# A change to a kernel

A Trainium2 kernel in raw Bass. Each change is traced through the code before it is run; then its result is given, and at the end why.

## The inputs

From the reference program:

~~~python
D_MODEL = 1024
BATCH = 1
SEQ = 512
DEPTH = 2
N_EVEN = (DEPTH + 1) // 2
N_ODD = DEPTH // 2
MLA_HEADS = 8
MLA_Q_RANK = 384
MLA_KV_RANK = 256
MLA_NOPE = 64
MLA_ROPE = 32
MLA_V = 64
MLA_QK = MLA_NOPE + MLA_ROPE
Q_BLOCK = 128
RET_HEADS = 8
RET_DK = 64
RET_DV = 64
RET_CHUNK = 128
RET_DECAY_BASE = 5.0
GLA_HEADS = 4
GLA_DK = 128
GLA_DV = 256
GLA_GATE_RANK = 16
GLA_TAU = 16.0
GLA_CHUNK = 64
D_FF = 2816
CONV_W = 3
ROPE_THETA = 10000.0
EPS = 1e-6
EVEN_SPLIT = (MLA_Q_RANK, MLA_KV_RANK, MLA_ROPE,
              RET_HEADS * RET_DK, RET_HEADS * RET_DK, RET_HEADS * RET_DV, RET_HEADS * RET_DV)
EVEN_IN = MLA_Q_RANK + MLA_KV_RANK + MLA_ROPE + 2 * RET_HEADS * RET_DK + 2 * RET_HEADS * RET_DV
EVEN_OUT = MLA_HEADS * MLA_V + RET_HEADS * RET_DV
ODD_SPLIT = (GLA_HEADS * GLA_DK, GLA_HEADS * GLA_DK, GLA_HEADS * GLA_DV, GLA_HEADS * GLA_DV,
             GLA_GATE_RANK, GLA_GATE_RANK)
ODD_OUT = GLA_HEADS * GLA_DV
D_MIX = D_MODEL
FOX_HEADS = 8
N_GROUPS = 4
def setup_inputs(seed=0):
    out = dict(first_inputs(seed))
    for name, value in second_inputs(seed + 1).items():
        if name != "x":
            out[name + "_2"] = value
    return out
def setup_inputs(seed=0):
    import zlib
    import numpy as np
    out = dict(_drawn_inputs(seed))
    spreads = {}
    factors = {'mla_q_norm': 8.0,
     'mla_kv_norm': 8.0,
     'mla_q_head_norm': 8.0,
     'mla_k_head_norm': 8.0,
     'ret_out_norm': 13.175,
     'gla_b_gate_fwd': 2.996,
     'gla_b_gate_bwd': 3.142,
     'gla_out_norm': 12.255,
     'ffn_conv_b': 2.75,
     's5_a_re_2': 64.0,
     's5_a_im_2': 31.928,
     's5_log_dt_2': 36.304,
     's5_b_re_2': 45.888,
     's5_b_im_2': 49.872,
     's5_c_re_2': 48.296,
     's5_c_im_2': 51.496,
     's5_b_glu_2': 200.0,
     'mlstm_conv_b_2': 48.455,
     'mlstm_i_bias_2': 64.0,
     'moe_b_group_2': 27.109,
     'moe_b_expert_2': 27.149,
     'ffn_norm': 4.205}
    for name, (base, spread) in spreads.items():
        noise = np.random.default_rng([zlib.crc32(name.encode()), seed]).standard_normal(out[name].shape)
        drawn = base * np.exp(spread * noise) if base else spread * noise
        out[name] = jnp.asarray(drawn.astype(out[name].dtype))
    for name, factor in factors.items():
        out[name] = (out[name] * factor).astype(out[name].dtype)
    return out
~~~

## The kernel

This version passes the check below. Parts that the changes do not touch are left out, as marked.

~~~python
from contextlib import ExitStack
import numpy as np
import concourse.bass as bass
from concourse import mybir
ALU = mybir.AluOpType
ACT = mybir.ActivationFunctionType
F32 = mybir.dt.float32
F16 = mybir.dt.float16
U32 = mybir.dt.uint32
I32 = mybir.dt.int32
AX = mybir.AxisListType.X
MUL, ADD, SUB, MAX, MIN = ALU.mult, ALU.add, ALU.subtract, ALU.max, ALU.min
S = 512
D = 1024
KT = 8
# ... lines 16 to 69 left out
    def up(self, *event):
        self.n += 1
        self.at[event] = self.n
        return self.sem, 1
# ... lines 74 to 79 left out
    def past(self, *event):
        return self.sem, self.at[event]
# ... lines 82 to 84 left out
    def past(self, *event):
        return self.sem, 0
# ... lines 87 to 94 left out
    def wait_ge(self, sem, value):
        if self.seen.get(id(sem), 0) < value:
            self.seen[id(sem)] = value
            self.e.wait_ge(sem, value)
class Parts:
    def __init__(self, hi, lo, inv, sig, tag, inv_at, hi_sig=None):
        self.hi, self.lo, self.inv, self.sig, self.tag, self.inv_at = hi, lo, inv, sig, tag, inv_at
# ... lines 102 to 106 left out
class Kernel:
# ... lines 108 to 121 left out
        self.PB = [ctx.enter_context(nc.psum_tensor(f"PB{i}", [128, S], F32)) for i in range(8)]
# ... lines 123 to 125 left out
        self.wide8 = self.wide.rearrange("p (t s) -> p t s", t=8)
# ... lines 127 to 144 left out
    def t(self, i, p0=0, p1=128):
        return self.T[p0:p1, i, :]
# ... lines 147 to 149 left out
    def cst(self, name, p=128, a=0, n=None):
        c, w = CST[name]
        n = w if n is None else n
        return self.csts[0:p, c + a:c + a + n]
# ... lines 154 to 160 left out
        lo = [self.WS[:, j, 1, n * q:n * q + n] for q in range(4)]
# ... lines 162 to 210 left out
def dve_scale(k, e, w, i):
    if i >= len(CHUNKS):
        return
    _, ar, tot, s, inv, tmp = k.split_cols(i)
# ... lines 215 to 231 left out
    _, raw, hi, lo = k.quarters(i)
# ... lines 233 to 251 left out
def dve_tile_scale(k, e, w, name, t, act):
    i, _ = place(name, t)
    _, _, _, _, inv, _ = k.split_cols(i)
# ... lines 255 to 371 left out
        e.scalar_tensor_tensor(lo[i], src, k.sc[:, 40:41], hi[i], MUL, SUB).then_inc(*v.up("lo", tag, i))
# ... lines 373 to 410 left out
def dve_added(k, e, w, stage, then, t):
    v, a = k.s(f"dve_{stage}"), k.s(f"act_{stage}")
    i = t - 1
    if then in ("rms", "mean") and 1 <= i < ADDED:
# ... lines 415 to 421 left out
        first = k.x[0] if then == "mean" and i == 1 else src[0]
# ... lines 423 to 483 left out
def even0_tiles(k):
    class At:
# ... lines 486 to 506 left out
        rows = [k.flat(22 + 2 * j, 24 + 2 * j, 768) for j in range(4)]
        kT, v, qT = [k.t(i) for i in range(8)], [k.t(8 + i) for i in range(4)], [k.t(34 + i) for i in range(8)]
        prob = [[k.wide8[:, 3 * u + i, :] for i in range(3)] for u in range(2)]
        probT = [[k.t(17), k.t(18)], [k.t(20), k.t(21)]]
# ... lines 511 to 521 left out
def even0_pe(k, e, w):
    m, p, a, v, g = even0_tiles(k), k.s("pe_even0"), k.s("act_even0"), k.s("dve_even0"), k.s("pool_even0")
    PB = k.PB
# ... lines 525 to 567 left out
    def value(s):
        j, i = s % 4, s // 4
        for u in range(2):
            w.wait_ge(*v.past("weigh", 2 * i + u, j))
        if s == 0:
            w.wait_ge(*a.past("rstd", "cq"))
        if i >= 2 and j == 0:
            w.wait_ge(*a.past("ret_out", i - 2))
        for u in range(2):
            h = 2 * i + u
            e.matmul(PB[4 + i % 2][64 * u:64 * u + 64, :], m.rv[j][:, 64 * h:64 * h + 64], m.st[2 * (s % 2) + u], start=j == 0,
                     stop=j == 3, skip_group_check=True).then_inc(*p.up("ret_value", h, j))
# ... lines 580 to 714 left out
def even0_act(k, e, w):
    m, p, a, v, g = even0_tiles(k), k.s("pe_even0"), k.s("act_even0"), k.s("dve_even0"), k.s("pool_even0")
    PB, H = k.PB, k.h
# ... lines 718 to 830 left out
    def prob(n, u):
# ... lines 832 to 908 left out
def even0_dve(k, e, w):
    m, p, a, v, g = even0_tiles(k), k.s("pe_even0"), k.s("act_even0"), k.s("dve_even0"), k.s("pool_even0")
    PB, H = k.PB, k.h
# ... lines 912 to 917 left out
        e.scalar_tensor_tensor(k.as_lo[i], m.h0[i], k.sc[:, 64:65], k.as_hi[i], MUL, SUB).then_inc(*v.up("lo", "norm", i))
# ... lines 919 to 1089 left out
    def share(n, u):
        w.wait_ge(*a.past("prob", n, u))
        e.reciprocal(m.den[u][n % 2], m.den[u][n % 2]).then_inc(*v.up("inv", n, u))
        w.wait_ge(*v.now())
        e.tensor_scalar(m.prob[u][n % 3], m.prob[u][n % 3], m.den[u][n % 2], None, MUL).then_inc(*v.up("share", n, u))
# ... lines 1095 to 1098 left out
        e.tensor_copy(m.probT[1][n % 2], PB[1][:, :]).then_inc(*v.up("turn", n))
# ... lines 1100 to 1145 left out
def ffn_at(k, layer):
    class At:
        stage, before = f"ffn{layer}", ("even0", "odd0")[layer]
        up, down = f"w_up{layer}", f"w_down{layer}"
# ... lines 1150 to 1153 left out
        s, inv = (k.sc[:, 40:41], k.sc[:, 88:89]), (k.sc[:, 41:42], k.sc[:, 89:90])
        hi = [k.t(i).bitcast(F16)[:, 0:S] for i in range(FF)]
        lo = [k.t(i).bitcast(F16)[:, S:2 * S] for i in range(FF)]
# ... lines 1157 to 1168 left out
def s5_pe(k, e, w, t):
# ... lines 1170 to 1182 left out
    if t == S5_KERN:
        w.wait_ge(*v.past("s5_out", 3))
        w.wait_ge(*a.past("s5_turn", 0))
        for c in range(4):
            for z in range(2):
                for q in range(4):
                    st = 32 * (4 * c + q)
                    out = k.PB[4][32 * q:32 * q + 32, 128 * c:128 * c + 128].rearrange("p (j o) -> p j o", j=4)
                    x = e.matmul(out, z5.bb[z][:, st:st + 32], z5.out4[z][:, :, st:st + 32], start=z == 0, stop=z == 1,
                                 skip_group_check=True)
# ... lines 1193 to 1397 left out
def ffn_act(k, e, w, layer):
# ... lines 1399 to 1409 left out
    def hi(i):
        g = int(i >= EARLY)
        w.wait_ge(*v.past("inv", "hid", g))
# ... lines 1413 to 1439 left out
def ffn_dve(k, e, w, layer):
# ... lines 1441 to 1449 left out
    def total(g):
        a0, a1 = ((0, EARLY), (EARLY, FF))[g]
        w.wait_ge(*k.s("act_junk").past(m.stage, "hid", a1 - 1))
        if g:
            w.wait_ge(*v.past("inv", "hid", 0))
# ... lines 1455 to 1460 left out
        e.scalar_tensor_tensor(m.lo[i], m.hid[i], m.s[int(i >= EARLY)], m.hi[i], MUL, SUB).then_inc(*v.up("lo", "hid", i))
# ... lines 1462 to 1501 left out
def dve_down(k, e, w, m):
    v = k.s(f"dve_{m.stage}")
    for t in range(8):
        dve_ahead(k, e, w, m.down, t, m.parts)
        i, out = place(m.down, t)[0], k.x[t]
        _, _, _, _, inv, _ = k.split_cols(i)
        late = k.sc[:, 36 + i % 4:37 + i % 4]
        w.wait_ge(*v.past("inv", "hid", 1))
        e.tensor_tensor(late, inv, m.inv[1], MUL).then_inc(*v.up("late", t))
# ... lines 1511 to 1538 left out
        hi, lo = [x.bitcast(F16)[:, 0:S] for x in gr], [x.bitcast(F16)[:, S:2 * S] for x in gr]
# ... lines 1540 to 1546 left out
def gla_state_past(h, n):
    back = 1 if h < 2 else 2
# ... lines 1549 to 1551 left out
    return k.PB[b[0 if q in (1, 2) else 1]][:, 256 * (q // 2):256 * (q // 2) + 256]
# ... lines 1553 to 1571 left out
def odd0_pe(k, e, w):
    m, p, a, v, g = odd0_at(k), k.s("pe_odd0"), k.s("act_odd0"), k.s("dve_odd0"), k.s("pool_odd0")
    PB = k.PB
# ... lines 1575 to 1635 left out
    def state(h, n):
        for d in range(2):
# ... lines 1638 to 1640 left out
            elif (h, n) == (2, 1):
                w.wait_ge(*v.past("inv", "mix"))
# ... lines 1643 to 1645 left out
        for d in range(2):
            c = n if d == 0 else 7 - n
            r0, q = 64 * (c % 2), c // 2
            e.matmul(PB[gla_state(h, n, d)][:, 0:256], m.kc[h][d][r0:r0 + 64, 128 * q:128 * q + 128],
                     m.gv[r0:r0 + 64, q, 256 * h:256 * h + 256], start=True, stop=True, skip_group_check=True).then_inc(
                *p.up("state", h, n, d))
    def inter(h, n):
# ... lines 1653 to 1655 left out
        for d in range(2):
            c = n if d == 0 else 7 - n
            r0, q = 64 * (c % 2), c // 2
            e.matmul(gla_out(k, h, q)[r0:r0 + 64, :], m.qb[h][d][:, 64 * c:64 * c + 64], m.sst[d][(n + 1) % 2], start=False,
                     stop=False, skip_group_check=True).then_inc(*p.up("inter", h, n, d))
    def back(h):
        w.wait_ge(*a.past("on", h, 3))
        for i in range(2):
            for q in range(4):
                o = 256 * q + 128 * i
                x = e.transpose(gla_back(k, h, i)[:, 128 * q:128 * q + 128], m.on[:, o:o + 128], k.cst("ident"))
            x.then_inc(*p.up("back", h, i))
    for h in range(4):
        intra(h)
        for n in range(8):
# ... lines 1671 to 1677 left out
            if (h, n) == (1, 6):
# ... lines 1679 to 1681 left out
                e.matmul(PB[0][:, 0:1], k.cst("ones"), k.small[:, 288:289], start=True, stop=True).then_inc(*p.up("bound"))
# ... lines 1683 to 1711 left out
def odd0_act(k, e, w):
    m, p, a, v, g = odd0_at(k), k.s("pe_odd0"), k.s("act_odd0"), k.s("dve_odd0"), k.s("pool_odd0")
    PB, H = k.PB, k.h
# ... lines 1715 to 1717 left out
    def gate(h, s, d):
# ... lines 1719 to 1747 left out
        if s == 7:
            w.wait_ge(*p.past("T", h, d))
            e.activation(m.kc[h][d], PB[tb][:, :], ACT.Copy).then_inc(*a.up("kdn", h, d))
# ... lines 1751 to 1776 left out
    def normed_rows(h):
# ... lines 1778 to 1782 left out
        if h:
            w.wait_ge(*p.past("back", h - 1, 1))
        for q in range(4):
            e.activation(m.on[:, 256 * q:256 * q + 256], gla_out(k, h, q), ACT.Copy, scale=m.ss[h % 2][:, q:q + 1]).then_inc(
# ... lines 1787 to 1791 left out
    def head_hi(h):
        w.wait_ge(*v.past("inv", "mix"))
# ... lines 1794 to 1813 left out
def odd0_dve(k, e, w):
    m, p, a, v, g = odd0_at(k), k.s("pe_odd0"), k.s("act_odd0"), k.s("dve_odd0"), k.s("pool_odd0")
    PB, H = k.PB, k.h
# ... lines 1817 to 1863 left out
    def head_out(h, i):
        w.wait_ge(*p.past("back", h, i))
# ... lines 1866 to 1873 left out
        e.scalar_tensor_tensor(m.lo[i], H[i], k.sc[:, 40:41], m.hi[i], MUL, SUB).then_inc(*v.up("lo", "mix", i))
    for h in range(4):
        for n in range(8):
# ... lines 1877 to 1899 left out
            if (h, n) == (1, 7):
# ... lines 1901 to 1903 left out
                scale_of(e, w, v, k.small[:, 289:290], 19, k.sc[:, 40:41], k.sc[:, 41:42], k.small[:, 290:291], "inv", "mix")
# ... lines 1905 to 1957 left out
def pe_layernorm(k, e, w, layer):
# ... lines 1959 to 1965 left out
    for i in range(KT):
        w.wait_ge(*a.past("ln_square", i))
        e.matmul(k.PB[1][:, :], k.cst("ones"), k.t(36 + i % 2), start=i == 0, stop=i == KT - 1).then_inc(*p.up("ln_sum", i))
    for n in range(2):
        for j in range(4):
            x = e.matmul(k.PB[7][32 * j:32 * j + 32, :], m.gwr[:, 4 * n + j, :], k.x[4 * n + j], start=n == 0, stop=n == 1,
                         skip_group_check=True)
# ... lines 1973 to 1977 left out
def act_layernorm(k, e, w, layer):
# ... lines 1979 to 1981 left out
    e.activation(k.t(39), k.PB[3][:, :], ACT.Copy, scale=1.0 / D).then_inc(*a.up("ln_mean"))
# ... lines 1983 to 1989 left out
def dve_layernorm(k, e, w, layer):
# ... lines 1991 to 1993 left out
    e.tensor_reduce(m.fold, k.cst("ident").rearrange("p (j e) -> p e j", j=4), AX, ADD).then_inc(*v.up("fold"))
# ... lines 1995 to 2005 left out
def pool_layernorm(k, e, w, layer, *done):
    m, stage = moe_at(k, layer), MIXER[layer]
    a, v, p, g = (k.s(f"{n}_{stage}") for n in ("act", "dve", "pe", "pool"))
    for event in done:
        w.wait_ge(*event)
    row = 2 * layer
    e.dma_start(k.T[:, 47, 0:160], k.ins[f"w_route{layer}"]).then_inc(*k.s("in_route").dma(layer))
    e.iota(m.slot.bitcast(I32), [[1, S]], base=0, channel_multiplier=0).then_inc(*g.up("slot_int"))
    w.wait_ge(*g.now())
    e.tensor_copy(m.slot, m.slot.bitcast(I32)).then_inc(*g.up("slot"))
    e.iota(m.num.bitcast(I32), [[1, NE]], base=0, channel_multiplier=0).then_inc(*g.up("num_int"))
    e.iota(m.tok.bitcast(I32), [[128, 4]], base=0, channel_multiplier=1).then_inc(*g.up("tok_int"))
    e.memset(m.fresh, 1.0).then_inc(*g.up("fresh", 0))
    e.memset(m.fresh64, 1.0).then_inc(*g.up("fresh", 1))
    e.memset(m.one16, 1.0).then_inc(*g.up("one16"))
    e.memset(m.gwr, 0.0).then_inc(*g.up("gain_route_zero"))
    e.memset(m.xT[0][0:64, :], 0.0).then_inc(*g.up("zero"))
    w.wait_ge(*g.now())
    e.tensor_copy(m.num, m.num.bitcast(I32)).then_inc(*g.up("num_copy"))
    e.tensor_copy(m.tok, m.tok.bitcast(I32)).then_inc(*g.up("tok"))
    e.memset(by4(m.fresh)[:, :, 0:1], 0.0).then_inc(*g.up("fresh", 2))
    e.memset(by4(m.fresh64)[:, :, 0:1], 0.0).then_inc(*g.up("fresh", 3))
    w.wait_ge(*g.now())
    e.tensor_scalar(m.tok16, m.tok, -2048.0, None, ADD).then_inc(*g.up("tok16"))
    e.tensor_scalar(m.own, m.num, 64.0, -1.0, MUL, ADD).then_inc(*g.up("own"))
    e.dma_start(k.out_d[layer][64 * NU - 64:64 * NU, :], m.xT[0][0:64, :]).then_inc(*k.s("out_zero").dma(layer))
    w.wait_ge(*k.s("in_route").past(layer))
    e.tensor_tensor(m.gwr[:, :, 0:20], m.wr, k.col("lng", 8 * row, n=8).unsqueeze(2).to_broadcast([128, 8, 20]), MUL).then_inc(
        *g.up("gain_route"))
    w.wait_ge(*a.past("ln_rstd"))
    w.wait_ge(*p.past("parts"))
    for i in range(4, KT):
        e.tensor_tensor(k.x[i], k.x[i], k.t(38), MUL).then_inc(*g.up("ln_scale", i))
def even1_at(k):
    class At:
        fq, fk = [k.t(i) for i in range(4)], [k.t(4 + i) for i in range(4)]
        vv = [k.t(8 + i) for i in range(4)]
        u = [k.t(i) for i in range(16, 20)]
        cum, c, t2, one = (k.t(i, 0, 8) for i in (20, 26, 27, 41))
# ... lines 2045 to 2052 stand in the diff
        mix = k.h
        s, undo = [k.sc[:, 88 + i:89 + i] for i in range(2)], [k.sc[:, 90 + i:91 + i] for i in range(2)]
        sums, totals, tmp = (k.small[:, a:a + 2] for a in (288, 290, 292))
        hi = [k.t(i).bitcast(F16)[:, 0:S] for i in (36, 37, 39)] + k.as_hi[3:]
        lo = [k.t(i).bitcast(F16)[:, S:2 * S] for i in (36, 37, 39)] + k.as_lo[3:]
    sig = k.s("dve_even1")
    At.glu = Parts(k.as_hi, k.as_lo, At.undo[0], sig, "y", sig.past("inv", "mix"))
    At.parts = Parts(At.hi, At.lo, At.undo[1], sig, "mix", sig.past("inv", "mix"))
    return At
def s5_at(k):
    class At:
# ... lines 2064 to 2075 left out
        kern = k.t(39)
        turn = [(k.t(21), k.t(22)), (k.t(28), k.t(33)), (k.t(12), k.t(13)), (k.t(23), k.t(40))]
# ... lines 2078 to 2089 stand in the diff
    n = 4 * h + i - 3
    return (n // 4, n % 4) if n >= 0 else None
# ... lines 2092 to 2097 left out
def even1_sp(k, e, w):
# ... lines 2099 to 2103 left out
    for h in range(8):
# ... lines 2105 to 2109 left out
        j, r = h % 2, slice(64 * (h % 2), 64 * (h % 2) + 64)
# ... lines 2111 to 2113 left out
        e.dma_start(m.kT[j][0:64, :], m.fk[h // 2][r, :]).then_inc(*k.s(f"in_head{j}").dma(h, "k"))
        e.dma_start(m.kT[j][64:65, :], m.cum[h:h + 1, :]).then_inc(*k.s(f"in_head{j}").dma(h))
# ... lines 2116 to 2122 stand in the diff
def even1_pe(k, e, w):
    m, z5 = even1_at(k), s5_at(k)
    p, a, v, g = k.s("pe_even1"), k.s("act_even1"), k.s("dve_even1"), k.s("pool_even1")
    PB = k.PB
# ... lines 2127 to 2136 left out
    def drive(z):
        if z:
            for q in range(4):
                w.wait_ge(*(v if q % 2 else a).past("s5_x", 0, q))
# ... lines 2141 to 2143 left out
        for c in range(4):
            for s in range(4):
                for q in range(4):
                    rows = slice(32 * q, 32 * q + 32)
                    x = e.matmul(PB[4 + q][:, 128 * c:128 * c + 128], z5.driveT[z][s][rows, 128 * c:128 * c + 128],
                                 m.u[c][rows, 128 * s:128 * s + 128], start=s == 0, stop=s == 3)
        x.then_inc(*p.up("s5_x", z))
# ... lines 2151 to 2159 left out
    def score(h, i):
        b, n = PB[fox_score_bank(h, i)], 128 * i + 128
        w.wait_ge(*k.s(f"in_head{h % 2}").past(h))
        if fox_score_past(h, i):
            w.wait_ge(*a.past("prob", *fox_score_past(h, i)))
        else:
            w.wait_ge(*a.past("rows", 3))
        e.matmul(b[:, 0:n], m.qT[h % 2][0:65, 128 * i:n], m.kT[h % 2][0:65, 0:n], start=True, stop=False, skip_group_check=True)
# ... lines 2168 to 2199 stand in the diff
            for q in range(4):
                rows = slice(32 * q, 32 * q + 32)
                o = 128 * c + 32 * j
                e.matmul(PB[7][rows, 128 * j:S], z5.kern[rows, o:o + 32], m.u[c][rows, 0:S - 128 * j], start=j == 0, stop=False,
                         skip_group_check=True)
        for t in range(4):
            for z in range(2):
                for q in range(4):
                    rows, st = slice(32 * q, 32 * q + 32), 32 * (4 * c + q)
                    w.wait_ge(*v.past("s5_state", q))
                    x = e.matmul(PB[7][rows, 128 * t + 1:128 * t + 128], z5.out[z][t + 1][:, st:st + 32],
                                 z5.w[z][q][:, 128 * c:128 * c + 127], start=False, stop=t == 3 and z == 1, skip_group_check=True)
        x.then_inc(*p.up("observe", c))
    def gate(t):
        if t == 3:
            w.wait_ge(*a.past("glu_gate", 0))
        else:
            w.wait_ge(*v.past("y", 3))
            w.wait_ge(*a.past("prob", 7, 3))
        pe_tile(k, e, w, "w_glu", t, m.glu, PB[GLU_BANKS[t]][:, :], t == 0)
# ... lines 2220 to 2255 stand in the diff
            e.matmul(bank, wh[:, q, c, :], act.lo[c], start=False, stop=False)
            x = e.matmul(bank, wl[:, q, c, :], act.hi[c], start=False, stop=n == KT - 1)
# ... lines 2258 to 2262 left out
def even1_act(k, e, w):
    m, z5 = even1_at(k), s5_at(k)
    p, a, v, g = k.s("pe_even1"), k.s("act_even1"), k.s("dve_even1"), k.s("pool_even1")
    PB = k.PB
# ... lines 2267 to 2275 left out
    def s5_x(z):
        for q in (0, 2):
            w.wait_ge(*p.past("s5_x", z))
            e.activation(z5.w[z][q], PB[4 + q][:, :], ACT.Copy).then_inc(*a.up("s5_x", z, q))
    def grow(i):
        w.wait_ge(*v.past("lo", "x", KT - 1))
        w.wait_ge(*p.past("fox_f"))
        for j in (i, i + 1):
            e.activation(k.x[j], k.x[j], ACT.Copy, scale=ALPHA).then_inc(*a.up("grow", j))
# ... lines 2285 to 2294 left out
    s5_x(0)
    for t in range(4, 8):
# ... lines 2297 to 2300 left out
        if t == 4:
            s5_x(1)
# ... lines 2303 to 2311 left out
    for q in range(4):
        act_ahead(k, e, w, "w_in_even_2", 12 + q)
        sc = act_evac(k, e, w, "w_in_even_2", 12, q)
        e.activation(m.vv[q], PB[q][:, :], ACT.Identity, scale=sc).then_inc(*a.up("rows", q))
        act_square(k, e, w, out, q)
        if q:
            w.wait_ge(*a.past("rows", q - 1))
            act_square_sum(k, e, w, 3 + q, m.vv[q - 1], "even1", "v", q - 1)
    def prob(h, i):
# ... lines 2321 to 2324 left out
        if h >= 2 and i == 0:
            w.wait_ge(*v.past("inv", h - 2))
        e.activation(m.prob[i][:, 0:n], PB[fox_score_bank(h, i)][:, 0:n], ACT.Exp, scale=-1.0,
# ... lines 2328 to 2342 stand in the diff
    def hi(c):
        if c < 3:
            w.wait_ge(*p.past("observe", 3))
# ... lines 2346 to 2349 left out
        w.wait_ge(*(v.past("glu", c - 4) if c >= 4 else a.past("back", c)))
        e.activation(m.hi[c], m.mix[c], ACT.Identity, scale=m.s[1]).then_inc(*a.up("hi", "mix", c))
    for i in range(4):
# ... lines 2353 to 2364 stand in the diff
                w.wait_ge(*a.past("gelu", i))
                act_square_sum(k, e, w, i, m.ys[i], "even1", "y", i)
            if h == 6:
                w.wait_ge(*v.past("inv", "mix"))
                e.activation(k.as_hi[i], m.ys[i], ACT.Identity, scale=m.s[0]).then_inc(*a.up("hi", "y", i))
        if h == 4:
# ... lines 2371 to 2380 stand in the diff
            *a.up("glu_gate", t))
    for t in range(3):
# ... lines 2383 to 2385 left out
    back(3)
# ... lines 2387 to 2389 left out
def even1_dve(k, e, w):
    m, z5 = even1_at(k), s5_at(k)
    p, a, v, g = k.s("pe_even1"), k.s("act_even1"), k.s("dve_even1"), k.s("pool_even1")
    PB = k.PB
# ... lines 2394 to 2400 left out
    def s5_x(z):
        for q in (1, 3):
            w.wait_ge(*p.past("s5_x", z))
            e.tensor_copy(z5.w[z][q], PB[4 + q][:, :]).then_inc(*v.up("s5_x", z, q))
    def rotate(q, what, back):
# ... lines 2406 to 2415 left out
        e.tensor_tensor(ur, ur, y, SUB if back else ADD).then_inc(*v.up(what, q, 4))
        w.wait_ge(*v.past(what, q, 3))
        e.tensor_tensor(ui, ui, x, ADD if back else SUB).then_inc(*v.up(what, q))
    def state_in(q):
        w.wait_ge(*a.past("sines", q))
        w.wait_ge(*(v if q % 2 else a).past("s5_x", 1, q))
        rotate(q, "state_in", False)
    def states(q):
        w.wait_ge(*v.past("state_in", q))
        for z in range(2):
            x = z5.w[z][q]
            for c in range(4):
                cc, st = slice(128 * c, 128 * c + 128), 4 * c + q
                mag = z5.mag4[:, st:st + 1].to_broadcast([128, 128])
                e.tensor_tensor_scan(x[:, cc], mag, x[:, cc], 0.0, MUL, ADD).then_inc(*v.up("scan", q, z, c))
        rotate(q, "s5_state", True)
    def angle(q):
        co, si = z5.turn[q]
        w.wait_ge(*k.s("dve_ffn1").past("s5_f4"))
        e.tensor_tensor(by_step(si), k.cst("ramp").unsqueeze(1).to_broadcast([128, 4, 128]),
# ... lines 2436 to 2447 left out
    s5_x(0)
# ... lines 2449 to 2458 left out
    s5_x(1)
    for t in range(5, 16):
        dve_ahead(k, e, w, "w_in_even_2", t, act)
        if t in (5, 7, 10, 12):
            state_in((5, 7, 10, 12).index(t))
        if t in (6, 8, 11, 13):
            states((6, 8, 11, 13).index(t))
    def top(h, i):
        n = 128 * i + 128
        w.wait_ge(*p.past("score", h, i))
        if h >= 2 and i == 0:
            w.wait_ge(*a.past("prob", h - 2, 3))
        e.tensor_reduce(m.low[h % 2][:, i:i + 1], PB[fox_score_bank(h, i)][:, 0:n], AX, MIN).then_inc(*v.up("top", h, i))
    def seen(c):
        w.wait_ge(*p.past("observe", c))
        e.scalar_tensor_tensor(m.ys[c].rearrange("p (c s) -> p s c", s=4), m.u[c].rearrange("p (s c) -> p s c", s=4),
# ... lines 2475 to 2493 stand in the diff
        e.tensor_tensor(m.mix[4 + t], m.ys[t], m.gate[t], MUL).then_inc(*v.up("glu", t))
    def glu_scale():
        w.wait_ge(*g.past("total", "mix"))
        scale_of(e, w, v, m.totals, 18, k.sc[:, 88:90], k.sc[:, 90:92], m.tmp, "inv", "mix")
        i = place("w_glu", 0)[0]
        _, _, _, _, inv, _ = k.split_cols(i)
        w.wait_ge(*k.s("dve_split").past("scale", i))
        w.wait_ge(*v.past("inv", "mix"))
        e.tensor_tensor(k.tile_scale(i), inv, m.glu.inv, MUL).then_inc(*k.s("dve_split").up("sc", i))
    def glu_lo(c):
        w.wait_ge(*a.past("hi", "y", c))
        e.scalar_tensor_tensor(k.as_lo[c], m.ys[c], m.s[0], k.as_hi[c], MUL, SUB).then_inc(*v.up("lo", "y", c))
    def lo(c):
        w.wait_ge(*a.past("hi", "mix", c))
        e.scalar_tensor_tensor(m.lo[c], m.mix[c], m.s[1], m.hi[c], MUL, SUB).then_inc(*v.up("lo", "mix", c))
    for i in range(4):
# ... lines 2510 to 2519 stand in the diff
            if h == 6:
                glu_scale() if i == 0 else glu_lo(i - 1)
            if h == 7 and i < 3:
# ... lines 2523 to 2529 stand in the diff
            dve_scale(k, e, w, out)
        if h == 6:
# ... lines 2532 to 2542 left out
def even1_pool(k, e, w):
# ... lines 2544 to 2552 left out
    pool_ahead(k, e, w, "w_in_even_2", range(16))
    pool_sum(k, e, w, place("w_out_even_2", 0)[0])
# ... lines 2555 to 2561 stand in the diff
IDS_AFTER = {1: 3, 3: 1, 5: 2}
MIXER = ("even1", "odd1")
# ... lines 2564 to 2620 left out
        before = k.T[:, 46, 384:448].rearrange("p (q e) -> p q e", q=4)
# ... lines 2622 to 2669 left out
def moe_pe(k, e, w, layer):
    m = moe_at(k, layer)
    p, a, v, g = (k.s(f"{n}_{m.stage}") for n in ("pe", "act", "dve", "pool"))
    PB = k.PB
    def row(q, half):
        if half:
            w.wait_ge(*a.past("row", q, 0))
        for i in range(4):
            w.wait_ge(*a.past("x_in", 4 * half + i))
            x = e.transpose(PB[q][:, 128 * i:128 * i + 128], k.x[4 * half + i][:, 128 * q:128 * q + 128], k.cst("ident"))
# ... lines 2680 to 2683 left out
    e.matmul(m.upto, k.cst("causal"), m.both.rearrange("p q e -> p (q e)"), start=True, stop=False, skip_group_check=True)
    w.wait_ge(*v.past("before", 3))
    e.matmul(m.upto[:, 16:64], k.cst("ones"), m.before[:, 0:3, :].rearrange("p q e -> p (q e)"), start=False, stop=True,
             skip_group_check=True)
    e.matmul(m.all_, k.cst("ones"), m.before[:, 3, :], start=True, stop=True, skip_group_check=True).then_inc(*p.up("count"))
    for q in range(4):
        row(q, 1)
    def ids(r, b0, b1):
        w.wait_ge(*v.past("match", r, 7, 128 if b1 - b0 == 1 else S))
        for b in range(b0, b1):
            c = 128 * (b - 4 * r)
            for i in range(8):
                x = e.matmul(PB[7][:, b:b + 1], m.onehot[:, i, c:c + 128], m.tok16[:, i % 4:i % 4 + 1], start=i == 0,
                             stop=i == 7, skip_group_check=True)
        x.then_inc(*p.up("ids", b1))
    def turn(b):
        w.wait_ge(*k.s(f"in_x{b % 2}").past(layer, b))
        for half in range(2):
            if b:
                w.wait_ge(*(v if half else a).past("turn", b - 1))
            else:
                w.wait_ge(*a.past("row", 3, 1))
            for i in range(4):
                c = 512 * half + 128 * i
                x = e.transpose(PB[half][:, 128 * i:128 * i + 128], m.xg[b % 2][:, c:c + 128], k.cst("ident"))
            x.then_inc(*p.up("turn", b, half))
# ... lines 2710 to 2722 left out
    def turn_hid_lone():
# ... lines 2724 to 2726 left out
        e.transpose(PB[4][:, 0:128], m.hid[b % 2][:, 0:128], k.cst("ident")).then_inc(*p.up("turn_hid", b))
    def down_lone():
# ... lines 2729 to 2733 left out
        for c in range(2):
            for u in range(2):
                r, n = slice(64 * u, 64 * u + 64), 1024 * c + 512 * u
                x = e.matmul(PB[5][r, :], m.hT[b % 2][:, 64 * c:64 * c + 64], m.dn[s][:, n:n + 512], start=c == 0, stop=c == 1,
                             skip_group_check=True)
# ... lines 2739 to 2741 left out
    def up(b):
        for u in range(2):
            w.wait_ge(*k.s(f"in_up{slot(b, u)}" if experts(b) else f"in_more_up{slot(b, u)}").past(layer, b))
        w.wait_ge(*a.past("turn", b))
        w.wait_ge(*v.past("turn", b))
        if b >= 2:
            w.wait_ge(*v.past("hid", b - 2))
        for c in range(KT):
            for u in range(2):
                r = slice(64 * u, 64 * u + 64)
                x = e.matmul(PB[2 + b % 2][r, :], m.xT[b % 2][:, 128 * c + 64 * u:128 * c + 64 * u + 64],
                             m.gu[slot(b, u)][:, 512 * c:512 * c + 512], start=c == 0, stop=c == KT - 1,
                             skip_group_check=True)
        x.then_inc(*p.up("up", b))
# ... lines 2756 to 2806 left out
    for q in range(4):
# ... lines 2808 to 2810 left out
        for i in range(KT):
            e.transpose(PB[i][:, 128 * q:128 * q + 128], m.z[q][:, 128 * i:128 * i + 128], k.cst("ident")).then_inc(
                *p.up("out", q, i))
def moe_act(k, e, w, layer):
    m = moe_at(k, layer)
    p, a, v, g = (k.s(f"{n}_{m.stage}") for n in ("pe", "act", "dve", "pool"))
    PB = k.PB
    for half in range(2):
# ... lines 2819 to 2822 left out
        for q in range(4):
            w.wait_ge(*p.past("row", q, half))
            e.activation(m.xrow[:, q, 512 * half:512 * half + 512], PB[q][:, :], ACT.Copy).then_inc(*a.up("row", q, half))
# ... lines 2826 to 2830 left out
    def turn(b):
        w.wait_ge(*p.past("turn", b, 0))
        if b >= 2:
            w.wait_ge(*p.past("up", b - 2))
        else:
            w.wait_ge(*k.s("out_zero").past(layer))
        e.activation(m.xT[b % 2][:, 0:512], PB[0][:, :], ACT.Copy).then_inc(*a.up("turn", b))
    def down(b):
# ... lines 2839 to 2841 left out
        e.activation(m.yst[b % 2][:, 0:512], PB[5][:, :], ACT.Copy).then_inc(*a.up("down", b))
# ... lines 2843 to 2847 left out
    def down_lone():
        w.wait_ge(*p.past("down", LONE))
        w.wait_ge(*k.s(f"out_y{LONE % 2}").past(layer, LONE - 2))
        e.activation(m.yst[LONE % 2][0:64, 0:512], PB[5][0:64, :], ACT.Copy).then_inc(*a.up("down", LONE))
# ... lines 2852 to 2867 left out
    for q in range(4):
# ... lines 2869 to 2871 left out
        e.activation(m.neg[:, q:q + 1], m.mu[:, q:q + 1], ACT.Copy, scale=-1.0 / D).then_inc(*a.up("mean", q))
# ... lines 2873 to 2890 left out
def moe_dve(k, e, w, layer):
    m = moe_at(k, layer)
    p, a, v, g = (k.s(f"{n}_{m.stage}") for n in ("pe", "act", "dve", "pool"))
    PB = k.PB
    def wide(a, n=4):
        return a.unsqueeze(2).to_broadcast([128, 4, n])
    def first(n, src, mx, eq, cum, fresh):
# ... lines 2898 to 2905 left out
        e.scalar_tensor_tensor(flat, cum, 1.0, flat, ALU.is_equal, MUL).then_inc(*v.up("first", n))
# ... lines 2907 to 2924 left out
    e.tensor_tensor(m.before[:, 1, :], m.both[:, 0, :], m.both[:, 1, :], ADD).then_inc(*v.up("before", 1))
    e.tensor_copy(m.before[:, 0, :], m.both[:, 0, :]).then_inc(*v.up("before", 0))
    w.wait_ge(*v.now())
    e.tensor_tensor(m.before[:, 2, :], m.before[:, 1, :], m.both[:, 2, :], ADD).then_inc(*v.up("before", 2))
    w.wait_ge(*v.now())
    e.tensor_tensor(m.before[:, 3, :], m.before[:, 2, :], m.both[:, 3, :], ADD).then_inc(*v.up("before", 3))
# ... lines 2931 to 2979 left out
    def turn(b):
        w.wait_ge(*p.past("turn", b, 1))
        if b >= 2:
            w.wait_ge(*p.past("up", b - 2))
        else:
            w.wait_ge(*k.s("out_zero").past(layer))
        e.tensor_copy(m.xT[b % 2][:, 512:1024], PB[1][:, :]).then_inc(*v.up("turn", b))
# ... lines 2987 to 3115 left out
def odd1_at(k):
    class At:
        qk = [k.t(i) for i in range(16)]
        vv = k.T[:, 16:24, :].rearrange("p (q a) b -> p q (a b)", q=4)
# ... lines 3120 to 3131 left out
        rows = (20, 12)
# ... lines 3133 to 3145 left out
def odd1_pe(k, e, w):
    m, p, a, v, g = odd1_at(k), k.s("pe_odd1"), k.s("act_odd1"), k.s("dve_odd1"), k.s("pool_odd1")
    PB = k.PB
# ... lines 3149 to 3172 left out
        h, lo = n // 4, 128 * (n % 4)
# ... lines 3174 to 3179 left out
    def value(n):
        h, j = n // 4, n % 4
        lo, st, b = 128 * j, m.st[j - 1] if j else m.acc[h % 2], PB[3 + h % 2]
        w.wait_ge(*v.past("score", n))
        if j == 0 and h >= 2:
            w.wait_ge(*v.past("num", h - 2))
        if n == 0:
            w.wait_ge(*v.past("ac"))
            w.wait_ge(*a.past("z"))
        e.matmul(b[:, lo:S], m.vv[:, j, 128 * h:128 * h + 128], st[:, lo:S], start=j == 0, stop=j == 3,
                 skip_group_check=True).then_inc(*p.up("value", n))
    def den(n):
# ... lines 3192 to 3198 left out
        e.matmul(PB[5][0:n_rows, 0:128], k.cst("oh20", 128, 19 - r, n_rows), m.acc[h % 2][:, 128 * j:128 * j + 128],
                 start=r == 0, stop=r == n_rows - 1, skip_group_check=True).then_inc(*p.up("den", n))
# ... lines 3201 to 3229 left out
def odd1_act(k, e, w):
    m, p, a, v, g = odd1_at(k), k.s("pe_odd1"), k.s("act_odd1"), k.s("dve_odd1"), k.s("pool_odd1")
    PB, name = k.PB, "w_in_odd_2"
# ... lines 3233 to 3249 left out
    for n in range(2):
        for q in range(4):
            act_ahead(k, e, w, name, 16 + 4 * n + q)
            sc = act_evac(k, e, w, name, 16 + 4 * n, q)
            e.activation(m.vv[:, q, 512 * n:512 * n + 512], PB[q][:, :], ACT.Identity, scale=sc).then_inc(*a.up("v", n, q))
# ... lines 3255 to 3264 left out
    def den(g):
        w.wait_ge(*p.past("den", 31 if g else 4 * EARLY_HEADS - 1))
        e.activation(m.den[g], PB[5][0:m.rows[g], 0:128], ACT.Abs).then_inc(*a.up("den", g))
# ... lines 3268 to 3270 left out
    for n in range(32):
        h, j, d = n // 4, n % 4, m.dd[n % 3]
        lo, mid = 128 * j, 128 * j + 128
# ... lines 3274 to 3283 left out
        if j == 3:
            e.activation(k.x[h], k.x[h], ACT.Copy, scale=ALPHA).then_inc(*a.up("grow", h))
# ... lines 3286 to 3295 left out
def odd1_dve(k, e, w):
    m, p, a, v, g = odd1_at(k), k.s("pe_odd1"), k.s("act_odd1"), k.s("dve_odd1"), k.s("pool_odd1")
    PB, name = k.PB, "w_in_odd_2"
# ... lines 3299 to 3318 left out
    e.tensor_scalar(m.mask, k.cst("causal"), -NEVER, NEVER, MUL, ADD).then_inc(*v.up("mask"))
# ... lines 3320 to 3344 left out
        lo = 128 * j
# ... lines 3346 to 3349 left out
    def score(n):
        h, j = n // 4, n % 4
        lo = 128 * j
# ... lines 3353 to 3356 left out
        if j and h:
            w.wait_ge(*p.past("value", n - 4))
# ... lines 3359 to 3363 left out
        lo = 128 * j
# ... lines 3365 to 3620 left out
    cut = np.cumsum([0, 384, 256, 32, 512, 512, 512, 512])
# ... lines 3622 to 3636 left out
        up = a["ffn_w_up"][l]
# ... lines 3638 to 3641 left out
        up = np.concatenate([a["moe_w_gate_2"][l], a["moe_w_up_2"][l]], 2).reshape(16, 8, 128, 512)
# ... lines 3643 to 3679 left out
~~~

## The check

Each version is built for the chip and then run in the instruction-level simulator with its race detector on. The run must end, and the outputs must be finite and agree with the reference within bounds. A version can fail by a data race, a semaphore race, a deadlock, NaN or inf, wrong values, a read of memory that it has not written, or a refusal by the build. The simulator fills memory that was never written with NaN and refuses most reads of bytes that still belong to an earlier tile.

## Change 1, to the kernel above

~~~diff
--- before.py
+++ after.py
@@ -2045,8 +2045,8 @@
         wf = k.wf[:, :].rearrange("p (k e) -> p k e", k=8)
         qsc = k.sc[:, 42:43]
         qT, kT = [k.t(24), k.t(25)], [k.t(26), k.t(27)]
-        prob, probT = [k.wide8[:, i, :] for i in (2, 3, 6, 7)], [k.t(12), k.t(13)]
-        rows = [k.t(i) for i in (23, 41, 38, 40)]
+        prob = [k.wide8[:, i, :] for i in (2, 3, 6, 7)]
+        kept, probT = [k.t(i) for i in (23, 41, 38, 40)], [k.t(12), k.t(13)]
         low, den, inv = ([k.small[:, a + 4 * i:a + 4 * i + 4] for i in range(2)] for a in (224, 248, 312))
         ys = [k.t(14), k.t(15), k.t(21), k.t(22)]
         gate = u
@@ -2078,12 +2078,23 @@
         scr = k.t(14), k.t(15)
         w = [[k.t(42 + q) for q in range(4)], [k.t(46 + q) for q in range(4)]]
     return At
-FOX_SCORE, FOX_TURN, FOX_OUT, FOX_BACK = (0, 1, 3), (2, 6), (4, 5), 7
+FOX_SCORE, FOX_TURN, FOX_OUT = (0, 1, 3), (2, 6), (4, 5)
 GLU_BANKS = (0, 1, 3, 0)
-DVE_TURNS = (2, 3, 4, 5, 6, 7)
 OBSERVE = {0: 0, 1: 1, 2: 2, 3: 3}
-FOX_BACKS = {5: 0, 6: 2}
 MIX_ORDER = (0, 1, 2, 4, 5, 6, 7, 3)
+def fox_turned(m, h, i):
+    return m.probT[i % 2] if h % 2 else m.kept[i]
+def fox_turn_on_act(h, i):
+    return h < 2 or i == 3
+def fox_turned_past(a, v, h, i):
+    return (a if fox_turn_on_act(h, i) else v).past("turn", h, i)
+def fox_turn_free(p, v, h, i):
+    t = h // 2
+    if h < 2:
+        return v.past("s5_state", 3) if h == 0 or i < 2 else p.past("value", 0, i - 2)
+    if h % 2 == 0:
+        return p.past("value", t - 1, i)
+    return p.past("value", t, i - 2) if i >= 2 else p.past("value", t - 1, i + 2)
 def fox_score_bank(h, i):
     return FOX_SCORE[(4 * h + i) % 3]
 def fox_score_past(h, i):
@@ -2116,7 +2127,7 @@
     sp_ahead(k, e, w, "w_glu", range(4))
     w.wait_ge(*k.s("pe_tile").past("w_glu", 3))
     w.wait_ge(*k.s("dve_even1").past("glu", 3))
-    w.wait_ge(*p.past("back", 3))
+    w.wait_ge(*p.past("value", 3, 3))
     sp_moe_weights(k, e, w, 0)
     sp_ahead(k, e, w, "w_out_even_2", range(4))
     sp_moe_fourth(k, e, w, 0)
@@ -2168,32 +2179,27 @@
         e.matmul(b[:, 128 * i:n], k.cst("nident"), k.cst("maskn"), start=False, stop=True, skip_group_check=True).then_inc(
             *p.up("score", h, i))
     def turn(h, i):
-        w.wait_ge(*a.past("prob", h, i))
+        w.wait_ge(*v.past("share", h, i))
         if h == 0 and i < 2:
             w.wait_ge(*a.past("s5_x", 1, 2))
             w.wait_ge(*a.past("rows", 3))
         else:
-            o = (h, i - 2) if i >= 2 else (h - 1, i + 2)
-            w.wait_ge(*(v if o[0] in DVE_TURNS else a).past("turn", *o))
+            w.wait_ge(*fox_turned_past(a, v, *((h, i - 2) if i >= 2 else (h - 1, i + 2))))
         for j in range(i + 1):
             x = e.transpose(PB[FOX_TURN[i % 2]][:, 128 * j:128 * j + 128], m.prob[i][:, 128 * j:128 * j + 128],
                             k.cst("ident"))
         x.then_inc(*p.up("turn", h, i))
-    def value(h, i):
-        w.wait_ge(*(v if h in DVE_TURNS else a).past("turn", h, i))
+    def value(t, i):
+        w.wait_ge(*fox_turned_past(a, v, 2 * t, i))
+        w.wait_ge(*fox_turned_past(a, v, 2 * t + 1, i))
         if i == 0:
-            w.wait_ge(*(v.past("divide", h - 2) if h >= 2 else (v if h else a).past("s5_x", 1, h)))
-        o = 64 * i
+            w.wait_ge(*(a.past("back", t - 2) if t >= 2 else (v if t else a).past("s5_x", 1, t)))
         for j in range(i + 1):
-            x = e.matmul(PB[FOX_OUT[h % 2]][:, o:o + 64], m.probT[i % 2][:, 128 * j:128 * j + 128], m.vv[j][:, 64 * h:64 * h + 64],
-                         start=j == 0, stop=j == i, skip_group_check=True)
-        x.then_inc(*p.up("value", h, i))
-    def back(t):
-        w.wait_ge(*v.past("divide", 2 * t + 1))
-        w.wait_ge(*(a.past("back", t - 1) if t else v.past("y", 3)))
-        for i in range(4):
-            x = e.transpose(PB[FOX_BACK][:, 128 * i:128 * i + 128], m.rows[i][:, 128 * t:128 * t + 128], k.cst("ident"))
-        x.then_inc(*p.up("back", t))
+            for h in (2 * t, 2 * t + 1):
+                r = slice(64 * (h % 2), 64 * (h % 2) + 64)
+                x = e.matmul(PB[FOX_OUT[t % 2]][r, 128 * i:128 * i + 128], m.vv[j][:, 64 * h:64 * h + 64],
+                             fox_turned(m, h, i)[:, 128 * j:128 * j + 128], start=j == 0, stop=j == i, skip_group_check=True)
+        x.then_inc(*p.up("value", t, i))
     def observe(c):
         w.wait_ge(*v.past(*(("y", c - 1) if c else ("s5_x", 1, 3))))
         for j in range(4):
@@ -2220,36 +2226,31 @@
     for i in range(4):
         score(0, i)
     for h in range(8):
-        if h == 6:
-            back(1)
         for i in range(4):
             if h < 7:
                 score(h + 1, i)
             turn(h, i)
             if h == 7:
                 gate(i)
-            if i:
-                value(h, i - 1)
-        if h in FOX_BACKS:
-            back(FOX_BACKS[h])
-        value(h, 3)
+            if h % 2 and i:
+                value(h // 2, i - 1)
+        if h % 2:
+            value(h // 2, 3)
         if h in OBSERVE:
             observe(OBSERVE[h])
     def free(bank):
         if bank in FOX_OUT:
-            w.wait_ge(*v.past("divide", 6 + FOX_OUT.index(bank)))
+            w.wait_ge(*a.past("back", 2 + FOX_OUT.index(bank)))
         elif bank in FOX_TURN:
-            w.wait_ge(*v.past("turn", 7, 3))
+            w.wait_ge(*fox_turned_past(a, v, 7, 2))
+            w.wait_ge(*fox_turned_past(a, v, 7, 3))
         else:
-            w.wait_ge(*a.past("back", 3))
             w.wait_ge(*a.past("glu_gate", 3))
     def tile(k, e, w, name, t, act, bank, first):
         i, q = place(name, t)
         wh, wl = k.weights(i)
         w.wait_ge(*k.s("dve_split").past("lo", i, 3))
         for n, c in enumerate(MIX_ORDER):
-            if first and n == 4:
-                back(3)
             if first:
                 w.wait_ge(*act.ready(c))
             e.matmul(bank, wh[:, q, c, :], act.hi[c], start=n == 0, stop=False)
@@ -2328,15 +2329,13 @@
                      bias=m.low[h % 2][:, i:i + 1], accum_out=m.den[h % 2][:, i:i + 1]).then_inc(*a.up("prob", h, i))
     def turn(h, i):
         w.wait_ge(*p.past("turn", h, i))
-        if h or i >= 2:
-            w.wait_ge(*p.past("value", *((h, i - 2) if i >= 2 else (h - 1, i + 2))))
-        else:
-            w.wait_ge(*v.past("s5_state", 2))
+        w.wait_ge(*fox_turn_free(p, v, h, i))
         n = 128 * i + 128
-        e.activation(m.probT[i % 2][:, 0:n], PB[FOX_TURN[i % 2]][:, 0:n], ACT.Copy).then_inc(*a.up("turn", h, i))
+        e.activation(fox_turned(m, h, i)[:, 0:n], PB[FOX_TURN[i % 2]][:, 0:n], ACT.Copy).then_inc(*a.up("turn", h, i))
     def back(t):
-        w.wait_ge(*p.past("back", t))
-        e.activation(m.mix[t], PB[FOX_BACK][:, :], ACT.Copy).then_inc(*a.up("back", t))
+        w.wait_ge(*p.past("value", t, 3))
+        w.wait_ge(*p.past("observe", 3))
+        e.activation(m.mix[t], PB[FOX_OUT[t % 2]][:, :], ACT.Copy).then_inc(*a.up("back", t))
     def gelu(i):
         w.wait_ge(*v.past("y", i))
         e.activation(m.ys[i], m.ys[i], ACT.Gelu_apprx_tanh).then_inc(*a.up("gelu", i))
@@ -2353,12 +2352,14 @@
         prob(0, i)
     act_square_sum(k, e, w, 7, m.vv[3], "even1", "v", 3)
     for h in range(7):
-        if h == 6:
-            back(1)
         for i in range(4):
-            if h not in DVE_TURNS:
+            if h < 2:
                 turn(h, i)
             prob(h + 1, i)
+            if h >= 2 and i == 3:
+                turn(h, 3)
+            if h >= 4 and i == 1:
+                back(h - 4)
             if h == 1:
                 act_hi_quarter(k, e, w, out, i)
             if h == 5:
@@ -2371,10 +2372,9 @@
             for i in range(4):
                 gelu(i)
             e.preload_act_table_set(LN_EXP)
-        if h in FOX_BACKS:
-            back(FOX_BACKS[h])
     for c in range(3):
         hi(c)
+    turn(7, 3)
     for t in range(4):
         sc = act_evac(k, e, w, "w_glu", t)
         e.activation(m.gate[t], PB[GLU_BANKS[t]][:, :], ACT.Sigmoid, scale=sc, bias=k.col("b_glu", t)).then_inc(
@@ -2475,19 +2475,17 @@
                                k.col("s5_d", c), PB[7][:, :].rearrange("p (s c) -> p s c", s=4), MUL, ADD).then_inc(*v.up("y", c))
     def turn(h, i):
         w.wait_ge(*p.past("turn", h, i))
-        w.wait_ge(*p.past("value", *((h, i - 2) if i >= 2 else (h - 1, i + 2))))
+        w.wait_ge(*fox_turn_free(p, v, h, i))
         n = 128 * i + 128
-        e.tensor_copy(m.probT[i % 2][:, 0:n], PB[FOX_TURN[i % 2]][:, 0:n]).then_inc(*v.up("turn", h, i))
-    def divide(h):
+        e.tensor_copy(fox_turned(m, h, i)[:, 0:n], PB[FOX_TURN[i % 2]][:, 0:n]).then_inc(*v.up("turn", h, i))
+    def inverse(h):
         j = h % 2
         w.wait_ge(*a.past("prob", h, 3))
         e.reciprocal(m.inv[j], m.den[j]).then_inc(*v.up("inv", h))
         w.wait_ge(*v.now())
-        w.wait_ge(*p.past("value", h, 3))
-        for i in range(4):
-            o = 64 * i
-            e.tensor_scalar(m.rows[i][:, 64 * h:64 * h + 64], PB[FOX_OUT[j]][:, o:o + 64], m.inv[j][:, i:i + 1], None,
-                            MUL).then_inc(*v.up("divide", h))
+    def share(h, i):
+        n = 128 * i + 128
+        e.tensor_scalar(m.prob[i][:, 0:n], m.prob[i][:, 0:n], m.inv[h % 2][:, i:i + 1], None, MUL).then_inc(*v.up("share", h, i))
     def glu(t):
         w.wait_ge(*a.past("glu_gate", t))
         w.wait_ge(*p.past("observe", 3))
@@ -2510,10 +2508,14 @@
         top(0, i)
     out = place("w_out_even_2", 0)[0]
     for h in range(8):
+        inverse(h)
+        share(h, 0)
         for i in range(4):
             if h < 7:
                 top(h + 1, i)
-            if h in DVE_TURNS:
+            if i < 3:
+                share(h, i + 1)
+            if not fox_turn_on_act(h, i):
                 turn(h, i)
             if h == 2:
                 dve_lo_quarter(k, e, w, out, i)
@@ -2523,7 +2525,6 @@
                 lo(i)
             if h == 7 and i:
                 glu(i - 1)
-        divide(h)
         if h in OBSERVE:
             seen(OBSERVE[h])
         if h == 0:
@@ -2555,7 +2556,7 @@
     w.wait_ge(*v.past("sum", "mix"))
     e.partition_all_reduce(m.totals, m.sums, 128, bass.bass_isa.ReduceOp.add).then_inc(*g.up("total", "mix"))
     pool_ahead(k, e, w, "w_out_even_2", range(8))
-    pool_layernorm(k, e, w, 0, p.past("back", 3), v.past("lo", "mix", KT - 1))
+    pool_layernorm(k, e, w, 0, p.past("value", 3, 3), v.past("lo", "mix", KT - 1))
 NE, NU, NB = 16, 32, 16
 ORDER = (0, 1, 2, 15, 3, 4, 14, 5, 6, 13, 7, 8, 12, 9, 11, 10)
 LONE = 3
~~~

### Trace

1. Hunks in order.
 - `even1_at`: `rows` goes. The tiles 23, 41, 38, 40 become `kept`; `prob` and `probT` keep their places.
 - Helpers: `FOX_BACK`, `DVE_TURNS` and `FOX_BACKS` go. `fox_turned`, `fox_turn_on_act`, `fox_turned_past` and `fox_turn_free` come.
 - `even1_sp`: the wait on `back` 3 becomes `value` (3, 3).
 - PE: `turn` waits on `share`; `value(t, i)` writes two 64-row halves of bank 4 or 5; PE `back` goes; the main loop, `free` and `tile` change.
 - ACT: `turn` picks a new target, `back` reads banks 4/5, the loop is reordered, and `turn(7, 3)` stands before the gate loop.
 - DVE: `divide` splits into `inverse` and `share`; turns move; the loop is reordered.
 - Pool: the wait on `back` 3 becomes `value` (3, 3).

2. Shape and place of the new product. For t=0, i=1, j=0..1, h=0,1: stationary `m.vv[j][:, 64h:64h+64]`, moving `fox_turned(m, h, i)[:, 128j:128j+128]`, output rows 0-63 or 64-127, columns 128-255. The output is [64, 128], which fits one bank, and it starts at partition 0 or 64. Do the interleaved groups of the two heads clear each other's accumulation bits? The Trainium skill (PSUM) states that the first matmul clears its bank over only the 32-partition quadrants it writes. Head 2t uses quadrants 0-1 and head 2t+1 quadrants 2-3. Groups of successive i finish before the next starts, and finished data is not cleared. This closes.

3. Normalising before the product. `inverse(h)` waits for `prob` (h, 3), takes the reciprocal, then `w.wait_ge(*v.now())` covers the read by `share`. `share(h, i)` scales `m.prob[i]` by row, in place. The transpose then waits `v.past("share", h, i)`. Rows of `prob` are queries, so the per-partition `m.inv[h % 2][:, i:i + 1]` is the right factor. This closes. The guard with which `prob(h+1, i)` overwrites `m.prob[i]` is in lines left out.

4. Reuse of turned buffers. Even h writes `kept[i]`, and `fox_turn_free` gives `value` (t-1, i), its last reader. Odd h writes `probT[i % 2]`: i=0 gives `value` (t-1, 2), i=1 gives (t-1, 3), i=2 gives (t, 0), i=3 gives (t, 1). These are the previous readers of those slots. For h=0, and for h=1 with i < 2, the wait is `s5_state` 3, which follows the rotations that use tiles 23, 40, 12 and 13 as `turn`. This closes.

5. Banks 4 and 5. `value(2, 0)` waits `back` 0 and `value(3, 0)` waits `back` 1. ACT issues `back(0)` at h=4, i=1, `back(1)` at h=5 and `back(2)` at h=6. `back(0)` needs `value` (0, 3), issued by PE at h=1, and `observe` 3, issued at h=3. No cycle appears here.

6. A middle trip, h=4. DVE: `inverse(4)`, `share(4,0)`, then at i=0 `top(5,0)`, `share(4,1)`, `turn(4,0)`. PE: `score(5,0)`, `turn(4,0)`, which needs `share(4,0)`. ACT at i=3: `prob(5,3)`, then `turn(4,3)`, which needs PE `turn(4,3)`, which needs `share(4,3)`. DVE issues that share at i=2, with `top(5,2)` before it, which needs only a score. The middle trips drain.

7. The last trip, h=7. DVE has extra work here: "if h == 7 and i: glu(i - 1)". Its issue order is:
 - before the loop: `inverse(7)`, `share(7,0)`
 - i=0: `share(7,1)`, `turn(7,0)`, `lo(0)`
 - i=1: `share(7,2)`, `turn(7,1)`, `lo(1)`, `glu(0)`
 - i=2: `share(7,3)`, `turn(7,2)`, `lo(2)`, `glu(1)`
 - i=3: `glu(2)`; there is no DVE turn, since `fox_turn_on_act` is true for i == 3.

 So `share(7,3)` stands behind `glu(0)`. What does `glu(0)` need? It opens with `w.wait_ge(*a.past("glu_gate", t))`, t=0.

8. Who signals `glu_gate` 0? ACT after its h loop: `hi(0)`, `hi(1)`, `hi(2)`, then the new `turn(7, 3)`, then `for t in range(4)` with the Sigmoid that does `a.up("glu_gate", t)`. Gate 0 therefore comes after `turn(7, 3)` in ACT's stream. The Trainium skill (PSUM) states that the ScalarE and VectorE queues are strict FIFO, so neither stream can step past its own blocked wait.

9. What does ACT `turn(7, 3)` need? `w.wait_ge(*p.past("turn", 7, 3))`. PE `turn(7, 3)` opens with `w.wait_ge(*v.past("share", 7, 3))`. The chain is:
 - DVE `glu(0)` waits for ACT `glu_gate` 0
 - ACT `glu_gate` 0 stands behind ACT `turn(7,3)`
 - ACT `turn(7,3)` waits for PE `turn(7,3)`
 - PE `turn(7,3)` waits for DVE `share(7,3)`
 - DVE `share(7,3)` stands behind DVE `glu(0)`.

 The cycle is complete.

10. Could the wait in `glu(0)` be met by another count? `up` raises one counter per ACT stage and `past` returns the count recorded for that event. The target of `glu_gate` 0 is larger than that of `turn(7,3)`, so ACT's semaphore cannot reach it while ACT is held. Could `seen` drop the wait? Only if DVE had already waited for an equal or higher ACT count. Its earlier ACT waits here are `hi` mix 1 and below, which all come before `turn(7,3)`. The wait is emitted.

11. The removed form for contrast: turns 7,0 to 7,3 were all on DVE under `DVE_TURNS`, PE `turn` waited only on ACT `prob` among the data, and ACT reached gate 0 without a head-7 turn. The new `share` on DVE and the new ACT turn create the cycle together.

12. Remaining places. `free` waits on `back` 2 and 3 and on turns (7,2) and (7,3), which covers the banks. SP and Pool waiting on `value` (3, 3) would keep `vv` and the turned tiles alive, but that count is never reached, so they hang too. No certain earlier fault shows in the steps above.

13. Weighing: the cycle of step 9 holds on every schedule, because each link is a printed wait or program order in one queue. The forecast is a deadlock in the last head, with DVE held at `glu(0)`, ACT at `turn(7, 3)` and PE at its transpose for (7, 3).

Verdict before the run: it deadlocks (chance of passing: 3 in 100).

### Result

The version deadlocked.

~~~text
DeadlockException: Deadlock detected!
simulate(): machine quiescent with 28 timeline(s) still parked — deadlock:
  core 0 I-13681: parked on SemWait { wait: SyncWait { sync_type: semaphore, id: 119, ant_name: Some("pe_even1"), wait_mode: sem_ge_imm, wait_value: Some(85), wait_reg: None }, receive_overhead_ns: 8 }
  core 0 I-18034: parked on SemWait { wait: SyncWait { sync_type: semaphore, id: 120, ant_name: Some("act_even1"), wait_mode: sem_ge_imm, wait_value: Some(112), wait_reg: None }, receive_overhead_ns: 7 }
  core 0 I-19754: parked on SemWait { wait: SyncWait { sync_type: semaphore, id: 180, ant_name: Some("act_junk"), wait_mode: sem_ge_imm, wait_value: Some(350), wait_reg: None }, receive_overhead_ns: 35 }
[cut]
~~~

## Trying a fix

Step 9 found it: `glu(0)` stands ahead of `share(7,3)`. The printed waits on `act_even1` 112 and `pe_even1` 85 likely belong to that ring; the message names no engine. `act_junk` 350 is likely downstream. All shares and DVE turns of head 7 must precede the first `glu`.

~~~diff
--- before.py
+++ after.py
@@ -2524,6 +2524,7 @@
             if h == 7 and i < 3:
                 lo(i)
-            if h == 7 and i:
-                glu(i - 1)
+            if h == 7 and i == 3:
+                for t in range(3):
+                    glu(t)
         if h in OBSERVE:
             seen(OBSERVE[h])
~~~

DVE now issues `share(7,3)`, `turn(7,2)` and `lo(2)` before `glu(0)`. PE can turn (7,3), ACT can copy it and reach `glu_gate` 0, which also frees PE's `gate(3)`. The `glu` order is unchanged, and `lo(0)` to `lo(2)` need only ACT's `hi`, ahead of its turn. The remaining risk is a race or an unguarded tile that the deadlock hid, likely in left-out lines around `kept` or `prob`. Chance of passing: 82 in 100.

The patched version passed the check.

The run confirms that the reordering lets the version finish and pass; the patched version was not run on a chip. The patch cures the fault and keeps the whole change. The try's "must precede the first `glu`" asks too much: `turn(7,2)` could follow `glu(0)`, since nothing that `glu_gate` 0 waits for needs it. So `glu(0)` could stand directly behind `share(7,3)`. Head 7 at i == 3 issues nothing else on DVE, so the patched order is `share(7,3)`, `turn(7,2)`, `lo(2)`, `glu(0)`, `glu(1)`, `glu(2)`, and `turn(7,2)` and `lo(2)` stand between `share(7,3)` and `glu(0)` without need. The printed code shows no other place to mend.

## Why change 1 failed

The deciding rule is the printed program order plus the strict FIFO of ScalarE and VectorE, which the Trainium skill (PSUM) states: a wait may not stand ahead of an instruction that it indirectly needs. Before the change `even1_dve` had no `share`, head 7 turned on DVE, and ACT had no head-7 turn before the gates, so `glu(0)` at i == 1 was harmless. A chip would hang too (not run).

The trace in hindsight. Steps 7 to 9 decided it, and they hold, read from printed lines. Step 10's point that the wait is really emitted fits the deadlock. Step 3 left open the guard with which `prob(h+1, i)` overwrites `m.prob[i]`. Step 4 argued from tiles 23, 40, 12 and 13 and did not settle earlier users of 41 and 38. The patched version keeps both arrangements and passes the check, which settles those doubts for the simulator. The trace named no second fault, and the run showed none.

To carry over. When a change inserts a producer step into one engine's loop and moves its consumer to another engine, write out the issue order of every queue in the chain, above all for a trip where extra work such as `glu(i - 1)` joins, and look for a wait that stands ahead of the increment it indirectly needs.
